# A change to a kernel

A Trainium2 kernel in raw Bass. Each change is traced through the code before it is run; then its result is given, and at the end why.

## The inputs

From the reference program:

~~~python
D_MODEL = 2048
BATCH = 1
SEQ = 512
DEPTH = 1
HG_HEADS = 8
HG_HEAD_DIM = 128
HG_WIDTH = HG_HEADS * HG_HEAD_DIM
ML_HEADS = 4
ML_QK_DIM = 128
ML_V_DIM = 256
ML_QK_WIDTH = ML_HEADS * ML_QK_DIM
ML_V_WIDTH = ML_HEADS * ML_V_DIM
ML_CONV = 4
CHUNK = 64
D_FF = 5632
FFN_CONV = 3
EPS = 1e-6
SPLIT_SIZES = (HG_WIDTH, HG_WIDTH, HG_WIDTH, HG_WIDTH, 2 * ML_QK_WIDTH, ML_V_WIDTH, ML_V_WIDTH, ML_HEADS, ML_HEADS, D_MODEL, D_MODEL)
IN_WIDTH = sum(SPLIT_SIZES)
FG_OFFSET = sum(SPLIT_SIZES[:8])
kernel_name = "hybrid_hgrn2_mlstm_convffn_block"
_drawn_inputs = setup_inputs
def setup_inputs(seed: int = 0) -> dict:
    key = jax.random.key(seed)
    ks = jax.random.split(key, 24)
    f32 = jnp.float32
    def nrm(k, shape, scale):
        return jax.random.normal(k, shape, f32) * scale
    def gains(k, shape):
        return 1.0 + nrm(k, shape, 0.05)
    b_in = nrm(ks[6], (DEPTH, IN_WIDTH), 0.02)
    b_in = b_in.at[:, FG_OFFSET:FG_OFFSET + ML_HEADS].add(jnp.linspace(3.0, 6.0, ML_HEADS, dtype=f32))
    return {
        "x": nrm(ks[0], (BATCH, SEQ, D_MODEL), 1.0),
        "norm_mix_pre": gains(ks[1], (DEPTH, D_MODEL)),
        "norm_mix_post": gains(ks[2], (DEPTH, D_MODEL)),
        "norm_ffn_pre": gains(ks[3], (DEPTH, D_MODEL)),
        "norm_ffn_post": gains(ks[4], (DEPTH, D_MODEL)),
        "w_in": nrm(ks[5], (DEPTH, D_MODEL, IN_WIDTH), D_MODEL ** -0.5),
        "b_in": b_in,
        "hg_lb_logits": nrm(ks[7], (DEPTH + 1, HG_WIDTH), 0.1),
        "hg_norm": gains(ks[8], (DEPTH, HG_WIDTH)),
        "ml_conv_w": nrm(ks[9], (DEPTH, ML_CONV, 2 * ML_QK_WIDTH), ML_CONV ** -0.5),
        "ml_conv_b": nrm(ks[10], (DEPTH, 2 * ML_QK_WIDTH), 0.02),
        "ml_norm": gains(ks[11], (DEPTH, ML_V_WIDTH)),
        "w_up_a": nrm(ks[12], (DEPTH, HG_WIDTH, D_MODEL), HG_WIDTH ** -0.5),
        "w_up_b": nrm(ks[13], (DEPTH, ML_V_WIDTH, D_MODEL), ML_V_WIDTH ** -0.5),
        "w_out": nrm(ks[14], (DEPTH, D_MODEL, D_MODEL), D_MODEL ** -0.5),
        "ffn_w_gate": nrm(ks[15], (DEPTH, D_MODEL, D_FF), D_MODEL ** -0.5),
        "ffn_w_up": nrm(ks[16], (DEPTH, D_MODEL, D_FF), D_MODEL ** -0.5),
        "ffn_conv_w": nrm(ks[17], (DEPTH, FFN_CONV, D_FF), FFN_CONV ** -0.5),
        "ffn_conv_b": nrm(ks[18], (DEPTH, D_FF), 0.02),
        "ffn_w_down": nrm(ks[19], (DEPTH, D_FF, D_MODEL), D_FF ** -0.5),
    }
def setup_inputs(seed=0):
    import zlib
    import numpy as np
    out = dict(_drawn_inputs(seed))
    spreads = {}
    factors = {'hg_lb_logits': 6.629, 'ml_conv_b': 6.63, 'ffn_conv_b': 4.901}
    for name, (base, spread) in spreads.items():
        noise = np.random.default_rng([zlib.crc32(name.encode()), seed]).standard_normal(out[name].shape)
        drawn = base * np.exp(spread * noise) if base else spread * noise
        out[name] = __import__('jax').numpy.asarray(drawn.astype(out[name].dtype))
    for name, factor in factors.items():
        out[name] = (out[name] * factor).astype(out[name].dtype)
    return out
~~~

## The kernel

This version passes the check below. Parts that the changes do not touch are left out, as marked.

~~~python
from contextlib import ExitStack
import concourse.bass as bass
from concourse import mybir
ALU = mybir.AluOpType
ACT = mybir.ActivationFunctionType
AX = mybir.AxisListType
F32 = mybir.dt.float32
F32R = mybir.dt.float32r
ds = bass.ds
P = 128
D = 2048
T = 512
KT = D // P
TT = T // P
CHUNK = 64
HG_H, HG_W = 8, 1024
ML_H, ML_V, ML_W = 4, 256, 1024
FF = 5632
FT = FF // P
FG = 4
EPS = 1e-6
SCALE = float(P) ** -0.5
# ... lines 23 to 29 stand in the diff
U_GA = U_Q + NU_Q
U_G = U_GA + NU_GA
U_QK = U_G + NU_G
U_V = U_QK + NU_QK
U_GB = U_V + NU_V
U_O = U_GB + NU_GB
U_UP = U_O + NU_O
U_OUT = U_UP + NU_UP
# ... lines 38 to 44 stand in the diff
PLB = 88
PHG = 104
PML = 112
PCB = 120
PCW = 128
# ... lines 50 to 52 left out
def build(nc, x, norm_mix_pre, norm_mix_post, norm_ffn_pre, norm_ffn_post, w_in, b_in, hg_lb_logits, hg_norm,
# ... lines 54 to 59 left out
    w_in_d, w_out_d, w_gate_d, w_up_d, w_down_d = map(ktiles, (w_in, w_out, ffn_w_gate, ffn_w_up, ffn_w_down))
# ... lines 61 to 64 left out
    with ExitStack() as ctx:
        def sb(name, shape, dt=F32):
            return ctx.enter_context(nc.sbuf_tensor(name, shape, dt))
        def sem(name):
            return ctx.enter_context(nc.semaphore(name))
        h_hi = sb("h_hi", [P, KT, T], F32R)
        h_lo = sb("h_lo", [P, KT, T], F32R)
        raw = sb("raw", [P, RING, U])
# ... lines 73 to 79 left out
        with nc.sbuf_tensor("arena", [P, ARENA], F32) as t:
# ... lines 81 to 91 left out
        def tiles(t):
# ... lines 93 to 95 left out
        def ar(kb, n):
            a = int(kb * KB)
            return arena[:, a:a + n]
# ... lines 99 to 133 left out
        m_a = ar(80, T)
        m_b = ar(82, T)
        m_sum = ar(84, 2 * T).rearrange("p (s t) -> p s t", s=2)
        x1 = ar(0, TT * D).rearrange("p (n d) -> p n d", n=TT)
        acc = ar(32, TT * D).rearrange("p (n d) -> p n d", n=TT)
        g_pre2 = ar(32, D)
        x_rows = ar(40, TT * D).rearrange("p (n d) -> p n d", n=TT)
        g_post = ar(72, D)
        junk2 = ar(80, D)
# ... lines 143 to 150 stand in the diff
        gbias = small[:, 72:73]
        cols = small[:, 128:176].rearrange("p (n k c) -> p n k c", n=TT, k=3)
        ss = small[:, 176:192]
        ms = small[:, 192:200]
        rstd = small[:, 200:208]
# ... lines 156 to 163 left out
        ps = ctx.enter_context(nc.psum_tensor("ps", [P, 8, 512], F32))
# ... lines 165 to 173 left out
        raw_loaded = [sem(f"raw_loaded{s}") for s in range(RING)]
        hi_ready = sem("hi_ready")
        lo_ready = sem("lo_ready")
        unit_done = sem("unit_done")
# ... lines 178 to 219 left out
        o_tok_done = sem("o_tok_done")
        o_evac = sem("o_evac")
        o_sq = sem("o_sq")
# ... lines 223 to 230 left out
        ff_hi = sem("ff_hi")
        ff_lo = sem("ff_lo")
        ff_chain = sem("ff_chain")
        dn_done = sem("dn_done")
# ... lines 235 to 241 stand in the diff
        def _(sp):
            def load(u, s, src):
                sp.wait_ge(lo_ready, u + 1)
                j, n = src.shape[1], src.shape[2]
                sp.dma_start(raw[:, s, :].rearrange("p (j n) -> p j n", j=j), src).then_inc(raw_loaded[s], 16)
                assert j * n == U
            def columns(first, units, w, c0, width=P):
                with sp.Fori(0, units // 2) as i:
# ... lines 250 to 255 left out
            def load_x(t):
                sp.wait_ge(xn_ready, t + 1)
                sp.dma_start(n_x[:, t % 2, :], x_d[t * P:(t + 1) * P, :]).then_inc(x_loaded[t % 2], 16)
# ... lines 259 to 261 left out
            sp.dma_start(n_gain, row_on_all(norm_mix_pre, 0, D)).then_inc(gain_loaded, 16)
# ... lines 263 to 272 left out
            columns(U_Q, NU_Q, w_in_d, C_Q)
            columns(U_GA, NU_GA, w_in_d, C_GA)
            columns(U_G, NU_G, w_in_d, C_G)
            columns(U_QK, NU_QK, w_in_d, C_QK)
            blocks(U_V, 2, w_in_d, C_V)
            columns(U_GB, NU_GB, w_in_d, C_GB)
            columns(U_O, NU_O, w_in_d, C_O)
            with sp.Fori(0, 8) as i:
# ... lines 281 to 294 stand in the diff
                    sp.dma_start(out_d[n * P:(n + 1) * P, a:b], acc[:, n, a:b]).then_inc(z_st, 16)
            sp.wait_ge(z_st, 16 * 2 * TT)
        @block.tensor
        def _(pe):
            pe.sem_inc(unit_done, RING)
            pe.sem_inc(turned, 8)
            for credit in (p_att, p_o1, b_p1):
                pe.sem_inc(credit, 1)
            def split_ready(u, part):
                if part == 0:
                    pe.wait_ge(hi_ready, u + 1)
                else:
                    pe.wait_ge(lo_ready, u + 1 + RING)
            def cm_unit(u, n, s, k_hi=h_hi, k_lo=h_lo):
# ... lines 309 to 311 left out
                for k in (k_hi, k_lo):
                    for j in range(KT):
                        pe.matmul(ps[:, 6 + s, :], w[0][:, j, :], k[:, j, :], start=(k is k_hi and j == 0), stop=False)
                split_ready(u, 1)
                for j in range(KT):
                    last = pe.matmul(ps[:, 6 + s, :], w[1][:, j, :], k_hi[:, j, :], start=False, stop=(j == KT - 1))
                last.then_inc(unit_done, 1)
            def cm_phase(first, n0, units):
# ... lines 320 to 328 stand in the diff
                        tok = slice(n * P, n * P + P)
                        pe.matmul(ps[:, b0 + n, :], k_hi[:, j0 + j, tok], w[0][:, j, :], start=(first and j == 0), stop=False)
                        pe.matmul(ps[:, b0 + n, :], k_hi[:, j0 + j, tok], w[1][:, j, :], start=False, stop=False)
# ... lines 332 to 338 stand in the diff
                for q in range(4):
                    if between:
                        between(q)
                    split_ready(u0 + q, 0)
                    split_ready(u0 + q, 1)
                    tm_products(0, q % 2, h_hi, h_lo, 4 * q, 4, q == 0, q == 3,
                                lambda n: pe.wait_ge(evac, e0 + n + 1), done)
            pe.wait_ge(consts, 2)
            def turn_tokens(rows, t, banks):
                pe.wait_ge(xn_ready, 2 + t + 1)
                for g in range(4):
                    pe.wait_ge(h_lo_ready, 4 * t + g + 1)
                    for k in range(4):
                        mm = pe.transpose(ps[:, banks[g], k * P:(k + 1) * P], rows[:, (4 * g + k) * P:(4 * g + k + 1) * P],
                                          ident[:, :])
                    mm.then_inc(turned, 1)
            def first_units(n, q):
# ... lines 356 to 360 left out
                for j in range(4):
                    for a, b in ((h_hi, 0), (h_hi, 1), (h_lo, 0)):
                        mm = pe.matmul(ps[:, n, :], a[:, 4 * q + j, tok], w[b][:, j, :],
                                       start=(q == 0 and j == 0 and a is h_hi and b == 0), stop=False)
                if n == TT - 1:
                    mm.then_inc(unit_done, 1)
# ... lines 367 to 387 left out
            with pe.Fori(0, TT) as i:
# ... lines 389 to 395 left out
                for h in range(HG_H):
                    mm = pe.matmul(hA_[:, h, :], ki[:, h, :], qd[:, h, :], start=True, stop=True)
# ... lines 398 to 400 left out
                for h in range(HG_H):
                    mm = pe.matmul(hT_[:, h, :], ke0[:, h, :], v_hg[:, ds(i, 1), h * P:(h + 1) * P], start=True, stop=True)
# ... lines 403 to 408 left out
                for h in range(HG_H):
                    mm = pe.matmul(hO_[0:CHUNK, h, :], qd[:, h, 0:CHUNK], sa[:, h, :], start=False, stop=False,
                                   skip_group_check=True)
                mm.then_inc(p_o0, 1)
                for h in range(HG_H):
                    mm = pe.matmul(hA_[:, h, :], ke1[:, h, :], v_hg[:, ds(i, 1), h * P:(h + 1) * P], start=True, stop=True)
# ... lines 415 to 417 left out
                for h in range(HG_H):
                    mm = pe.matmul(hO_[CHUNK:P, h, :], qd[:, h, CHUNK:P], sb_[:, h, :], start=False, stop=True,
# ... lines 420 to 423 left out
                for h in range(HG_H):
                    mm = pe.transpose(hT_[:, h, :], on[:, h, :], ident[:, :])
# ... lines 426 to 431 left out
            for k, (a, b) in enumerate(((wg_hi, h_hi), (wg_hi, h_lo), (wg_lo, h_hi))):
                for j in range(KT):
                    mm = pe.matmul(ps[:, 4, :], a[:, j, :], b[:, j, :], start=(k == 0 and j == 0), stop=(k == 2 and j == KT - 1))
            mm.then_inc(gates_done, 1)
            tm_block(U_V, tok_evac, 8, tok_done)
            def cols_of_rows(q):
                if q == 1:
                    pe.wait_ge(r_e, 3)
                    for n in range(TT):
                        for k, row in enumerate((row_a, row_w, row_r3)):
                            mm = pe.transpose(ps[:, 4, 12 * n + 4 * k:12 * n + 4 * k + 4], row[:, n * P:(n + 1) * P],
# ... lines 443 to 450 left out
            with pe.Fori(0, TT) as i:
# ... lines 452 to 462 left out
                for h in range(ML_H):
                    mm = pe.matmul(mR[:, h, :], ident[0:ML_H, h:h + 1].broadcast_to([ML_H, P]), row_r2[:, ds(i * P, P)], start=True, stop=True)
                mm.then_inc(b_p1, 1)
# ... lines 466 to 480 left out
                for h in range(ML_H):
                    pe.matmul(mN[0:CHUNK, h, :], qst[:, h, 0:CHUNK], ca[:, h, :], start=False, stop=False,
                              skip_group_check=True)
                    mm = pe.matmul(ps[0:CHUNK, 3, DEN(h)], qst[:, h, 0:CHUNK], nstate[:, h:h + 1], start=False,
                                   stop=False, skip_group_check=True)
                mm.then_inc(b_n0, 1)
# ... lines 487 to 492 left out
                for h in range(ML_H):
                    pe.matmul(mN[CHUNK:P, h, :], qst[:, h, CHUNK:P], cb[:, h, :], start=False, stop=True,
                              skip_group_check=True)
                    mm = pe.matmul(ps[CHUNK:P, 3, DEN(h)], qst[:, h, CHUNK:P], nstate[:, 4 + h:5 + h], start=False,
                                   stop=True, skip_group_check=True)
                mm.then_inc(b_n1, 1)
                unit(2)
                pe.wait_ge(b_hn, i + 1)
                for h in range(8):
                    mm = pe.transpose(mOT[:, 4 * (h % 2) + h // 2, :], hm8[:, h, :], ident[:, :])
                mm.then_inc(b_ot, 1)
# ... lines 504 to 507 left out
            with pe.Fori(0, 4) as i:
                for h in range(2):
                    pe.wait_ge(up_evac, 2 * i + h + 1)
                    for s, (y_h, y_l) in enumerate(((ya_hi, ya_lo), (yb_hi, yb_lo))):
                        if s == 1:
                            pe.wait_ge(y_lo, 1 + 16)
                            pe.wait_ge(cm_evac, N_O + NU_O + 2)
                        u = U_UP + 4 * i + 2 * h + s
                        w = [t[:, s, :].rearrange("p (j n) -> p j n", j=8) for t in (w_hi, w_lo)]
                        for a, (wk, yk) in enumerate(((0, y_h), (0, y_l), (1, y_h))):
                            if a != 1:
                                split_ready(u, wk)
                            for d in range(2):
                                for j in range(8):
                                    mm = pe.matmul(ps[:, 4 * h + 2 * s + d, :], w[wk][:, j, d * P:(d + 1) * P], yk[:, j, :],
# ... lines 523 to 529 stand in the diff
                split_ready(u, 0)
                split_ready(u, 1)
                pe.wait_ge(h_lo_ready, 4 + 16 + 8 * n + 8)
                w = [t[:, s, :].rearrange("p (j n) -> p j n", j=KT) for t in (w_hi, w_lo)]
                tok = slice(n * 2 * P, (n + 1) * 2 * P)
                for a, b in ((0, h_hi), (0, h_lo), (1, h_hi)):
                    for j in range(KT):
                        mm = pe.matmul(ps[:, 4 + s, tok], w[a][:, j, :], b[:, j, tok],
# ... lines 538 to 549 stand in the diff
                    pe.wait_ge(dn_evac, 16 * i + (12, 12, 16, 16)[f])
                    for s in range(2):
                        w = [t[:, s, :].rearrange("p (j n) -> p j n", j=KT) for t in (w_hi, w_lo)]
                        split_ready(u0 + 2 * f + s, 0)
                        for k in (h_hi, h_lo):
                            for j in range(KT):
                                pe.matmul(ps[:, bank + s, :], w[0][:, j, :], k[:, j, :], start=(k is h_hi and j == 0), stop=False)
                        split_ready(u0 + 2 * f + s, 1)
# ... lines 558 to 565 stand in the diff
                    w = [t[:, d % 2, :].rearrange("p (j n) -> p j n", j=FG) for t in (w_hi, w_lo)]
                    if d == 0:
# ... lines 568 to 587 stand in the diff
        def _(act):
            for s_, n in ((cm_evac, 2), (a_o, 1), (a_ot, 1), (b_otc, 1), (o_evac, 4)):
                act.sem_inc(s_, n)
            act.sem_inc(gate_stored, 16)
            def split_hi(u, rnd, s):
                act.wait_ge(raw_loaded[s], 16 * rnd + 16)
                act.wait_ge(unit_done, u + 1)
                act.copy(w_hi[:, s, :], raw[:, s, :]).then_inc(hi_ready, 1)
            def turned_hi(t, banks, groups=range(4)):
                for g in groups:
                    act.wait_ge(turned, 8 + 4 * t + g + 1)
                    n = t % TT
                    act.copy(h_hi[:, 4 * g:4 * g + 4, n * P:(n + 1) * P],
                             ps[:, banks[g], :].rearrange("p (k t) -> p k t", k=4)).then_inc(h_hi_ready, 1)
            for t in range(TT):
                act.wait_ge(x_loaded[t % 2], 16 * (t // 2) + 16)
                act.wait_ge(ms_ready, t + 1)
                act.activation(n_junk, n_x[:, t % 2, :], ACT.Square, accum_out=ss[:, 0:1]).then_inc(sq_done, 1)
# ... lines 606 to 616 left out
            def columns(first, units, evac):
                un = units_of(first, 2)
                with act.Fori(0, units // 2) as i:
                    for s in range(2):
                        split_hi(*un(i, s + 1))
                        act.wait_ge(unit_done, first + 2 * i + s + 1 + RING)
# ... lines 623 to 642 left out
            def gate_unit(i, k, u0, n0, tmp, which):
                m = 4 * i + k
                act.wait_ge(unit_done, u0 + m + 1 + RING)
# ... lines 646 to 717 left out
            def ml_step(i, last):
# ... lines 719 to 726 left out
                act.activation(ml_sq, ml_h, ACT.Square).then_inc(b_sq, 1)
# ... lines 728 to 738 left out
            columns(U_O, NU_O, gating(ACT.Sigmoid, 48, yb_hi, 8))
            un_up = units_of(U_UP, 2)
            with act.Fori(0, 8) as i:
                split_hi(*un_up(i, 1))
                split_hi(*un_up(i, 2))
                for d in range(2):
# ... lines 745 to 757 stand in the diff
                for n in range(TT):
# ... lines 759 to 788 stand in the diff
                for f in range(FG):
                    bank = (4, 6, 0, 2)[f]
                    if not (first and f == 0):
                        split_hi(*un_ff(i, 2 * f + 1))
                    act.wait_ge(unit_done, u0 + 2 * f + 1 + RING)
                    act.wait_ge(ff_conv, FG * i + f + 1)
                    act.copy(ff_pad[:, 0, 2:2 + T], ps[:, bank, :]).then_inc(ff_gate, 1)
                    split_hi(*un_ff(i, 2 * f + 2))
                    act.wait_ge(ff_conv, FG * i + f + 2)
                    act.activation(ff_c, ff_c, ACT.Gelu_apprx_tanh).then_inc(ff_gelu, 1)
# ... lines 799 to 820 stand in the diff
            pool.memset(neg_half, -0.5).then_inc(mem_zero, 1)
            pool.wait_ge(consts, 1)
            pool.affine_select(out=ident[:, :], in_=ident[:, :], compare_op=ALU.not_equal, fill=1.0, base=0,
                               pattern=[[-1, P]], channel_multiplier=1).then_inc(consts, 1)
# ... lines 825 to 827 left out
            rows = [(0, PB, tile_rows(b_in[:, 0:C_IG])), (0, PB_GATES, tile_rows(b_in[:, C_GA:C_GA + 2 * D])),
# ... lines 829 to 882 left out
            pool.wait_ge(mg_used, 2 + 8)
            pool.wait_ge(m_lo, 1 + KT)
            pool.dma_start(g_post, row_on_all(norm_mix_post, 0, D)).then_inc(gp_loaded, 16)
            for n in range(TT):
# ... lines 887 to 893 stand in the diff
                else:
                    pool.wait_ge(ms_ready, 1 + TT + n + 1)
                    power(1, 4 + n).then_inc(rstd_ready, 1)
            pool.wait_ge(sq_done, 2 * TT)
            pool.memset(ff_pad[:, 0, 0:2], 0.0).then_inc(z_free, 1)
# ... lines 899 to 910 stand in the diff
                          (y_mul, 2), (y_lo, 1), (qk_conv_s, 1), (b_ms, 1), (b_h, 1), (mg_used, 2), (up_evac, 2),
                          (ff_conv, 1), (dn_evac, 16)):
                dve.sem_inc(s_, n)
            def split_lo(u, rnd, s):
                dve.wait_ge(hi_ready, u + 1)
                dve.tensor_tensor(w_lo[:, s, :], raw[:, s, :], f32(w_hi[:, s, :]), ALU.subtract).then_inc(lo_ready, 1)
# ... lines 917 to 924 left out
            def row_ms(t, total, a):
                dve.wait_ge(sq_done, t + 1)
                dve.tensor_scalar(ms[:, a:a + 1], total, 1.0 / D, EPS, ALU.mult, ALU.add).then_inc(ms_ready, 1)
            def row_scale(t, src, gain, to, a):
                dve.wait_ge(rstd_ready, t + 1)
                dve.scalar_tensor_tensor(out=to, in0=src, scalar=rstd[:, a:a + 1], in1=gain, op0=ALU.mult,
                                         op1=ALU.mult).then_inc(xn_ready, 1)
            def turned_lo(t, banks):
                n = t % TT
                for g in range(4):
                    dve.wait_ge(h_hi_ready, 4 * t + g + 1)
                    rows, tok = slice(4 * g, 4 * g + 4), slice(n * P, (n + 1) * P)
                    dve.tensor_tensor(h_lo[:, rows, tok], ps[:, banks[g], :].rearrange("p (k t) -> p k t", k=4),
                                      f32(h_hi[:, rows, tok]), ALU.subtract).then_inc(h_lo_ready, 1)
# ... lines 939 to 956 left out
            def f_affine(h, s, i):
                dve.wait_ge(cm_evac, N_F + h + 3)
                dve.tensor_scalar(flat(f_all, h), flat(f_all, h), omlb[:, ds(h, 1)], lb[:, ds(h, 1)], ALU.mult,
                                  ALU.add).then_inc(f_ready, 1)
# ... lines 961 to 1136 left out
            def ml_step(i, last):
# ... lines 1138 to 1152 left out
                dve.tensor_tensor(hd, mKQ, hd, ALU.mult).then_inc(b_sc, 1)
# ... lines 1154 to 1158 left out
                dve.tensor_scalar(den[:, 0:4], ps[:, 3, 0:4], -1.0, None, ALU.mult).then_inc(b_den, 1)
# ... lines 1160 to 1166 left out
                dve.tensor_tensor(heads(ml_h, ML_H), mN, den[:, 4:8].unsqueeze(2).broadcast_to([P, ML_H, ML_V]),
                                  ALU.mult).then_inc(b_h, 1)
# ... lines 1169 to 1171 left out
                dve.tensor_reduce(ss[:, 0:4], heads(ml_sq, ML_H), AX.X, ALU.add).then_inc(b_den, 1)
                dve.wait_ge(b_den, 5 * i + 5)
                dve.tensor_scalar(ms[:, 0:4], ss[:, 0:4], 1.0 / ML_V, EPS, ALU.mult, ALU.add).then_inc(b_ms, 1)
                dve.wait_ge(b_r, i + 1)
                dve.tensor_tensor(heads(ml_h, ML_H), heads(ml_h, ML_H),
                                  rstd[:, 0:4].unsqueeze(2).broadcast_to([P, ML_H, ML_V]), ALU.mult).then_inc(b_hn, 1)
# ... lines 1178 to 1185 left out
            def merge(i, j, s):
                split_lo(U_UP + 2 * j + 1, U_UP // 2 + j, 1)
                split_lo(U_UP + 2 * j + 2, U_UP // 2 + j + 1, 0)
                dve.wait_ge(unit_done, U_UP + 2 * j + 2 + RING)
                dve.wait_ge(mg_loaded[s], 32 * i + 32)
                for d in range(2):
# ... lines 1192 to 1199 left out
                    dve.tensor_tensor(m_sum[:, d, :], m_a, m_b, ALU.add).then_inc(m_ready, 1)
                    dve.wait_ge(m_hi, 2 * j + d + 1)
                    dve.tensor_tensor(flat(h_lo, 2 * j + d), m_sum[:, d, :], f32(flat(h_hi, 2 * j + d)),
                                      ALU.subtract).then_inc(m_lo, 1)
                dve.sem_inc(mg_used, 1)
            dve.sem_inc(m_lo, 1)
            with dve.Fori(0, 4) as i:
                for s in range(2):
# ... lines 1208 to 1214 stand in the diff
                for q in range(4):
                    split_lo(*un_out(i, q + 1))
                dve.wait_ge(gp_loaded, 16)
                for n in range(TT):
                    out_evac(i, n)
            for q in range(4):
                split_lo(*un_out(3, q + 1))
            def mix_ms(n):
                out_evac(3, n)
                then(dve.tensor_reduce(ms[:, n:n + 1], ss[:, 4 * n:4 * n + 4], AX.X, ALU.add))
                dve.tensor_scalar(ms[:, n:n + 1], ms[:, n:n + 1], 1.0 / D, EPS, ALU.mult, ALU.add).then_inc(r_ms, 1)
            def x1_rows(n):
                dve.wait_ge(r_pow, n + 1)
                dve.wait_ge(o_evac, 4 + 12 + n + 1)
                dve.scalar_tensor_tensor(out=x1[:, n, :], in0=x1[:, n, :], scalar=rstd[:, n:n + 1], in1=x_rows[:, n, :],
                                         op0=ALU.mult, op1=ALU.add).then_inc(r_x1, 1)
            def x1_norm(n):
                row_ms(TT + n, ss2[:, n:n + 1], 4 + n)
                row_scale(TT + n, x1[:, n, :], g_pre2, x_rows[:, n, :], 4 + n)
            t_banks = (6, 7, 0, 1)
# ... lines 1235 to 1250 stand in the diff
            turned_lo(TT + 2, t_banks)
            turned_lo(TT + 3, t_banks)
            un_ff = units_of(U_FF, FF_UNITS)
            def mlp_step(i, first=False, last=False):
                u0 = U_FF + FF_UNITS * i
                for f in range(FG):
                    bank = (4, 6, 0, 2)[f]
                    t = FG * i + f
                    if not (first and f == 0):
                        split_lo(*un_ff(i, 2 * f + 1))
                    split_lo(*un_ff(i, 2 * f + 2))
                    dve.wait_ge(ff_gate, t + 1)
                    dve.tensor_scalar(ff_c, ff_pad[:, 0, 2:2 + T], prm[:, ds(PFW1 + FT + t, 1)], prm[:, ds(PFB + t, 1)],
                                      ALU.mult, ALU.add).then_inc(ff_chain, 1)
                    dve.wait_ge(ff_chain, 2 * t + 1)
                    dve.scalar_tensor_tensor(out=ff_c, in0=ff_pad[:, 0, 1:1 + T], scalar=prm[:, ds(PFW1 + t, 1)], in1=ff_c,
                                             op0=ALU.mult, op1=ALU.add).then_inc(ff_chain, 1)
                    dve.wait_ge(ff_chain, 2 * t + 2)
                    dve.scalar_tensor_tensor(out=ff_c, in0=ff_pad[:, 0, 0:T], scalar=prm[:, ds(PFW0 + t, 1)], in1=ff_c,
                                             op0=ALU.mult, op1=ALU.add).then_inc(ff_conv, 1)
                    dve.wait_ge(ff_gelu, t + 1)
                    dve.wait_ge(unit_done, u0 + 2 * f + 2 + RING)
                    dve.tensor_tensor(ff_v, ps[:, bank + 1, :], ff_c, ALU.mult).then_inc(ff_mul, 1)
                    dve.wait_ge(ff_hi, t + 1)
# ... lines 1275 to 1282 stand in the diff
                            dve.wait_ge(dn_done, 3 * (4 * i + d) + n + 1)
                        else:
                            dve.wait_ge(unit_done, u0 + 2 * FG + d + 1 + RING)
                        part = acc[:, n, 512 * d:512 * d + 512]
                        if first:
# ... lines 1288 to 1313 stand in the diff
            mlp_step(0, first=True)
            dve.wait_ge(dn_evac, 16 * 2)
            with dve.Fori(1, FF_STEPS - 1) as i:
# ... lines 1317 to 1323 stand in the diff
_OUT_SHAPE = (1, T, D)
def kernel(**inputs):
    import numpy as np
    import concourse.bacc as bacc
# ... lines 1328 to 1338 left out
~~~

## The check

Each version is built for the chip and then run in the instruction-level simulator with its race detector on. The run must end, and the outputs must be finite and agree with the reference within bounds. A version can fail by a data race, a semaphore race, a deadlock, NaN or inf, wrong values, a read of memory that it has not written, or a refusal by the build. The simulator fills memory that was never written with NaN and refuses most reads of bytes that still belong to an earlier tile.

## Change 1, to the kernel above

~~~diff
--- before.py
+++ after.py
@@ -23,7 +23,7 @@
 C_Q, C_F, C_I, C_G, C_QK, C_V, C_O, C_IG, C_GA, C_GB = 0, 1024, 2048, 3072, 4096, 5120, 6144, 7168, 7176, 9224
 U = 2048
 RING = 2
-NU_F, NU_Q, NU_I, NU_GA, NU_G, NU_QK, NU_V, NU_GB, NU_O, NU_UP, NU_OUT = 8, 8, 8, 16, 8, 8, 8, 16, 8, 16, 16
+NU_F, NU_Q, NU_I, NU_GA, NU_G, NU_QK, NU_V, NU_GB, NU_O, NU_UP, NU_OUT = 8, 8, 8, 16, 8, 8, 8, 16, 8, 16, 20
 U_I = 0
 U_F = U_I + NU_I
 U_Q = U_F + NU_F
@@ -38,7 +38,8 @@
 U_FF = U_OUT + NU_OUT
 FF_UNITS = 3 * FG
 FF_STEPS = FT // FG
-UNITS = U_FF + FF_UNITS * FF_STEPS
+UNITS = U_FF + FF_UNITS * FF_STEPS + 4
+HALVES = ((0, 1), (2, 3))
 N_F, N_Q, N_GA, N_G, N_QK, N_GB, N_O = 0, 8, 16, 32, 40, 48, 64
 PB = 0
 PB_GATES = 56
@@ -143,8 +144,8 @@
         ff_pad = ar(80, 2 * (T + 2)).rearrange("p (s t) -> p s t", s=2)
         ff_c = ar(84.5, T)
         ff_v = ar(86.5, T)
-        z_gain = raw[:, 0, :]
-        z_junk = ar(80, 512)
+        z_gain = ar(80, D)
+        z_junk = ar(88.5, 512)
         lb = small[:, 0:8]
         omlb = small[:, 8:16]
         lb_t = small[:, 16:40]
@@ -235,7 +236,7 @@
         dn_evac = sem("dn_evac")
         gf_loaded = sem("gf_loaded")
         z_sq, z_ms, z_r, z_y, z_o, z_st = (sem(n) for n in ("z_sq", "z_ms", "z_r", "z_y", "z_o", "z_st"))
-        z_free, z_o0, z_sc = sem("z_free"), sem("z_o0"), sem("z_sc")
+        z_free, z_o0, z_sc, z_g = sem("z_free"), sem("z_o0"), sem("z_sc"), sem("z_g")
         block = ctx.enter_context(nc.Block())
         ZQ = D // 4
         @block.sync
@@ -281,14 +282,18 @@
                 load(U_UP + 2 * i, 0, up_a_d[:, :, ds(256 * i, 256)])
                 load(U_UP + 2 * i + 1, 1, up_b_d[:, :, ds(256 * i, 256)])
             blocks(U_OUT, 4, w_out_d, 0)
+            for q in range(4):
+                load(U_OUT + 16 + q, q % 2, w_out_d[:, 4 * q:4 * q + 4, 3 * 512:D])
             with sp.Fori(0, FF_STEPS) as i:
                 for f in range(FG):
                     load(U_FF + FF_UNITS * i + 2 * f, 0, w_gate_d[:, :, ds((FG * i + f) * P, P)])
                     load(U_FF + FF_UNITS * i + 2 * f + 1, 1, w_up_d[:, :, ds((FG * i + f) * P, P)])
                 for d in range(4):
                     load(U_FF + FF_UNITS * i + 2 * FG + d, d % 2, w_down_d[:, ds(FG * i, FG), 512 * d:512 * d + 512])
-            sp.wait_ge(lo_ready, UNITS - 1 + RING)
+            sp.wait_ge(ff_lo, FT)
             sp.dma_start(z_gain, row_on_all(norm_ffn_post, 0, D)).then_inc(gf_loaded, 16)
+            for d in range(4):
+                load(UNITS - 4 + d, d % 2, w_down_d[:, FT - FG:FT, 512 * d:512 * d + 512])
             for n in range(TT):
                 for a, b, done in ((0, ZQ, z_o0), (ZQ, D, z_o)):
                     sp.wait_ge(done, n + 1)
@@ -320,9 +325,9 @@
                 with pe.Fori(0, units // 2) as i:
                     for s in range(2):
                         cm_unit(first + 2 * i + s, n0 + 2 * i + s, s)
-            def tm_products(b0, s, k_hi, k_lo, j0, nj, first, last, before, done):
+            def tm_products(b0, s, k_hi, k_lo, j0, nj, first, last, before, done, tiles=range(TT)):
                 w = [t[:, s, :].rearrange("p (j n) -> p j n", j=nj) for t in (w_hi, w_lo)]
-                for n in range(TT):
+                for n in tiles:
                     if first:
                         before(n)
                     for j in range(nj):
@@ -332,7 +337,7 @@
                         mm = pe.matmul(ps[:, b0 + n, :], k_lo[:, j0 + j, tok], w[0][:, j, :], start=False,
                                        stop=(last and j == nj - 1))
                     if last:
-                        mm.then_inc(done if n < TT - 1 else unit_done, 1)
+                        mm.then_inc(done if n != tiles[-1] else unit_done, 1)
                 if not last:
                     mm.then_inc(unit_done, 1)
             def tm_block(u0, evac, e0, done, between=None):
@@ -523,7 +528,7 @@
                                                    start=(a == 0 and j == 0), stop=(a == 2 and j == 7))
                         mm.then_inc(unit_done, 1)
             pe.wait_ge(up_evac, 2 + 7)
-            with pe.Fori(0, 4) as i:
+            with pe.Fori(0, 3) as i:
                 tm_block(U_OUT + 4 * i, o_evac, 4 * i, o_tok_done, lambda q: pe.wait_ge(m_lo, 1 + 4 * (q + 1)))
             def first_hidden(n, s):
                 u = U_FF + s
@@ -538,12 +543,23 @@
                                        start=(n == 0 and j == 0 and a == 0 and b is h_hi), stop=False, skip_group_check=True)
                 if n:
                     mm.then_inc(unit_done, 1)
-            for n in range(TT):
+            for half, tiles in enumerate(HALVES):
+                for q in range(4):
+                    u = U_OUT + 12 + 4 * half + q
+                    split_ready(u, 0)
+                    split_ready(u, 1)
+                    tm_products(0, q % 2, h_hi, h_lo, 4 * q, 4, q == 0, q == 3,
+                                lambda n: pe.wait_ge(o_evac, 12 + n + 1), o_tok_done, tiles)
+                    if half == 1 and q == 2:
+                        for n in HALVES[0]:
+                            turn_tokens(x_rows[:, n, :], TT + n, (6, 7, 0, 1))
+            first_hidden(0, 0)
+            first_hidden(0, 1)
+            for n in HALVES[1]:
                 turn_tokens(x_rows[:, n, :], TT + n, (6, 7, 0, 1))
-                if n % 2:
-                    first_hidden(n // 2, 0)
-                    first_hidden(n // 2, 1)
-            def mlp_step(i, first=False):
+            first_hidden(1, 0)
+            first_hidden(1, 1)
+            def mlp_step(i, first=False, halves=None):
                 u0 = U_FF + FF_UNITS * i
                 for f in range(1 if first else 0, FG):
                     bank = (4, 6, 0, 2)[f]
@@ -558,8 +574,10 @@
                         for j in range(KT):
                             mm = pe.matmul(ps[:, bank + s, :], w[1][:, j, :], h_hi[:, j, :], start=False, stop=(j == KT - 1))
                         mm.then_inc(unit_done, 1)
-                for d in range(4):
-                    u = u0 + 2 * FG + d
+                parts = halves or (tuple(range(TT)),)
+                for part, d in ((part, d) for part in range(len(parts)) for d in range(4)):
+                    u = u0 + 2 * FG + 4 * part + d
+                    tiles = parts[part]
                     split_ready(u, 0)
                     split_ready(u, 1)
                     b0 = 4 if d % 2 == 0 else 0
@@ -568,20 +586,21 @@
                         pe.wait_ge(ff_mul, FG * i + 2)
                         for j in range(FG):
                             pe.wait_ge(ff_lo, FG * i + j + 1)
-                            for n in range(TT):
+                            for n in tiles:
                                 tok = slice(n * P, n * P + P)
                                 pe.matmul(ps[:, b0 + n, :], act_hi[:, j, tok], w[0][:, j, :], start=(j == 0), stop=False)
                                 pe.matmul(ps[:, b0 + n, :], act_hi[:, j, tok], w[1][:, j, :], start=False, stop=False)
                                 mm = pe.matmul(ps[:, b0 + n, :], act_lo[:, j, tok], w[0][:, j, :], start=False, stop=(j == FG - 1))
                                 if j == FG - 1:
-                                    mm.then_inc(dn_done if n < TT - 1 else unit_done, 1)
+                                    mm.then_inc(dn_done if n != tiles[-1] else unit_done, 1)
                     else:
                         tm_products(b0, d % 2, act_hi, act_lo, 0, FG, True, True,
-                                    lambda n: pe.wait_ge(dn_evac, 16 * (i + 1) + 4 * (d - 2) + n + 1) if d >= 2 else None, dn_done)
+                                    lambda n: pe.wait_ge(dn_evac, 16 * (i + 1) + len(tiles) * (4 * part + d - 2)
+                                                         + n - tiles[0] + 1) if d >= 2 else None, dn_done, tiles)
             mlp_step(0, True)
             with pe.Fori(1, FF_STEPS - 1) as i:
                 mlp_step(i)
-            mlp_step(FF_STEPS - 1)
+            mlp_step(FF_STEPS - 1, halves=HALVES)
         def units_of(first, per):
             return lambda i, k: (first + per * i + k, first // 2 + (per // 2) * i + k // 2, k % 2)
         @block.scalar
@@ -745,13 +764,19 @@
                     act.wait_ge(m_ready, 2 * i + d + 1)
                     act.copy(h_hi[:, ds(2 * i + d, 1), :].rearrange("p a t -> p (a t)"), m_sum[:, d, :]).then_inc(m_hi, 1)
             un_out = units_of(U_OUT, 4)
-            def out_square(i, n):
-                if n < TT - 1:
+            def out_square(i, n, halves=False):
+                if halves:
+                    if n % 2 == 0:
+                        act.wait_ge(o_tok_done, 9 + n // 2 + 1)
+                    else:
+                        act.wait_ge(unit_done, U_OUT + 12 + 4 * (n // 2 + 1) + RING)
+                elif n < TT - 1:
                     act.wait_ge(o_tok_done, 3 * i + n + 1)
                 else:
                     act.wait_ge(unit_done, U_OUT + 4 * i + 4 + RING)
-                act.wait_ge(o_evac, 4 * i + n + 4)
+                act.wait_ge(o_sq, 4 * i + n + 1)
                 act.activation(junk2[:, 0:512], ps[:, n, :], ACT.Square, accum_out=ss[:, ds(4 * n + i, 1)]).then_inc(o_sq, 1)
+            act.sem_inc(o_sq, 1)
             with act.Fori(0, 3) as i:
                 for q in range(4):
                     split_hi(*un_out(i, q + 1))
@@ -759,30 +784,42 @@
                     out_square(i, n)
             def x1_square(n):
                 act.wait_ge(r_x1, n + 1)
-                act.wait_ge(o_sq, 15 if n == 0 else 16)
+                act.wait_ge(o_sq, 1 + 12 + 2 * (n // 2) + 2)
                 if n:
                     act.wait_ge(sq_done, TT + n)
                 act.activation(junk2, x1[:, n, :], ACT.Square, accum_out=ss2[:, n:n + 1]).then_inc(sq_done, 1)
             for q in range(4):
                 split_hi(*un_out(3, q + 1))
             t_banks = (6, 7, 0, 1)
-            for n in range(TT - 1):
-                out_square(3, n)
+            out_square(3, 0, True)
+            out_square(3, 1, True)
+            split_hi(*un_out(4, 1))
             x1_square(0)
-            out_square(3, TT - 1)
-            turned_hi(TT, t_banks, (0, 1))
+            split_hi(*un_out(4, 2))
+            split_hi(*un_out(4, 3))
             x1_square(1)
-            turned_hi(TT, t_banks, (2, 3))
+            turned_hi(TT, t_banks)
             turned_hi(TT + 1, t_banks)
-            split_hi(U_FF + 1, U_FF // 2, 1)
+            split_hi(*un_out(4, 4))
+            out_square(3, 2, True)
+            out_square(3, 3, True)
+            split_hi(*un_out(4, 5))
             x1_square(2)
             x1_square(3)
             turned_hi(TT + 2, t_banks)
             turned_hi(TT + 3, t_banks)
             un_ff = units_of(U_FF, FF_UNITS)
+            def final_squares(half, d):
+                for k, n in enumerate(HALVES[half]):
+                    count = 8 * half + 2 * d + k
+                    act.wait_ge(dn_evac, 16 * FF_STEPS + count + 1)
+                    if count:
+                        act.wait_ge(z_sq, count)
+                    act.activation(z_junk, acc[:, n, 512 * d:512 * d + 512], ACT.Square,
+                                   accum_out=ss[:, 4 * n + d:4 * n + d + 1]).then_inc(z_sq, 1)
             def final_scale(n):
                 act.wait_ge(z_r, n + 1)
-                act.wait_ge(z_y, 4)
+                act.wait_ge(z_g, 6 * (n // 2) + 2)
                 act.activation(acc[:, n, 0:ZQ], acc[:, n, 0:ZQ], ACT.Copy, scale=rstd[:, n:n + 1]).then_inc(z_sc, 1)
             def mlp_step(i, first=False, last=False):
                 u0 = U_FF + FF_UNITS * i
@@ -799,22 +836,21 @@
                     act.wait_ge(ff_mul, FG * i + f + 1)
                     act.copy(act_hi[:, f, :], ff_v).then_inc(ff_hi, 1)
                 for d in range(4):
-                    if not (last and d == 3):
-                        split_hi(*un_ff(i, 2 * FG + d + 1))
+                    split_hi(*un_ff(i, 2 * FG + d + 1))
                     if last:
-                        for n in range(TT):
-                            act.wait_ge(dn_evac, 16 + 16 * i + 4 * d + n + 1)
-                            if d or n:
-                                act.wait_ge(z_sq, 4 * d + n)
-                            act.activation(z_junk, acc[:, n, 512 * d:512 * d + 512], ACT.Square,
-                                           accum_out=ss[:, 4 * n + d:4 * n + d + 1]).then_inc(z_sq, 1)
-                            if d == 3 and n:
-                                final_scale(n - 1)
+                        final_squares(0, d)
             mlp_step(0, first=True)
             with act.Fori(1, FF_STEPS - 1) as i:
                 mlp_step(i)
             mlp_step(FF_STEPS - 1, last=True)
-            final_scale(TT - 1)
+            for d in range(4):
+                if d < 3:
+                    split_hi(*un_ff(FF_STEPS - 1, 2 * FG + d + 5))
+                final_squares(1, d)
+                if d < 2:
+                    final_scale(d)
+            final_scale(2)
+            final_scale(3)
         @block.gpsimd
         def _(pool):
             pool.memset(ident[:, :], 0.0).then_inc(consts, 1)
@@ -887,7 +923,7 @@
                 pool.wait_ge(o_evac, 4 + 2 * n + 1)
                 pool.dma_start(x_rows[:, n, :], x_d[n * P:(n + 1) * P, :]).then_inc(x2_loaded, 16)
             pool.dma_start(g_pre2, row_on_all(norm_ffn_pre, 0, D)).then_inc(x2_loaded, 16)
-            for what, n in (("mix", 0), ("mix", 1), ("x1", 0), ("mix", 2), ("mix", 3), ("x1", 1), ("x1", 2), ("x1", 3)):
+            for what, n in (("mix", 0), ("mix", 1), ("x1", 0), ("x1", 1), ("mix", 2), ("mix", 3), ("x1", 2), ("x1", 3)):
                 if what == "mix":
                     pool.wait_ge(r_ms, n + 1)
                     power(1, n).then_inc(r_pow, 1)
@@ -899,12 +935,25 @@
             def final_add(n):
                 pool.wait_ge(z_sc, n + 1)
                 pool.tensor_tensor(acc[:, n, 0:ZQ], acc[:, n, 0:ZQ], x1[:, n, 0:ZQ], ALU.add).then_inc(z_o0, 1)
-            for n in range(TT):
+            def final_gain(half, d):
+                for k, n in enumerate(HALVES[half]):
+                    pool.wait_ge(z_sq, 8 * half + 2 * d + k + 1)
+                    part = slice(512 * d, 512 * d + 512)
+                    pool.tensor_tensor(acc[:, n, part], acc[:, n, part], z_gain[:, part], ALU.mult).then_inc(z_g, 1)
+            def final_power(n):
                 pool.wait_ge(z_ms, n + 1)
                 power(1, n).then_inc(z_r, 1)
-                if n:
-                    final_add(n - 1)
-            final_add(TT - 1)
+            pool.wait_ge(gf_loaded, 16)
+            for d in range(3):
+                final_gain(0, d)
+            for n in range(2):
+                final_power(n)
+                final_add(n)
+                final_gain(1, n)
+            final_gain(1, 2)
+            for n in HALVES[1]:
+                final_power(n)
+                final_add(n)
         @block.vector
         def _(dve):
             for s_, n in ((lo_ready, RING), (xn_ready, 2), (h_lo_ready, 4), (tok_evac, 4), (ms_ready, 1), (v_ms, 1),
@@ -1208,7 +1257,7 @@
                     merge(i, 2 * i + s, s)
             un_out = units_of(U_OUT, 4)
             def out_evac(i, n):
-                dve.wait_ge(o_sq, 4 * i + n + 1)
+                dve.wait_ge(o_sq, 1 + 4 * i + n + 1)
                 dve.tensor_tensor(x1[:, n, ds(512 * i, 512)], ps[:, n, :], g_post[:, ds(512 * i, 512)], ALU.mult)\
                     .then_inc(o_evac, 1)
             with dve.Fori(0, 3) as i:
@@ -1235,16 +1284,20 @@
             dve.wait_ge(x2_loaded, 16 * (TT + 1))
             mix_ms(0)
             x1_rows(0)
+            split_lo(*un_out(4, 1))
             mix_ms(1)
             x1_norm(0)
+            split_lo(*un_out(4, 2))
             x1_rows(1)
-            mix_ms(2)
-            mix_ms(3)
+            split_lo(*un_out(4, 3))
             x1_norm(1)
             turned_lo(TT, t_banks)
             turned_lo(TT + 1, t_banks)
+            split_lo(*un_out(4, 4))
+            mix_ms(2)
             x1_rows(2)
-            split_lo(U_FF + 1, U_FF // 2, 1)
+            split_lo(*un_out(4, 5))
+            mix_ms(3)
             x1_norm(2)
             x1_rows(3)
             x1_norm(3)
@@ -1275,8 +1328,10 @@
                     dve.tensor_tensor(act_lo[:, f, :], ff_v, f32(act_hi[:, f, :]), ALU.subtract).then_inc(ff_lo, 1)
                     dve.wait_ge(ff_lo, t + 1)
                 for d in range(4):
-                    if not (last and d == 3):
-                        split_lo(*un_ff(i, 2 * FG + d + 1))
+                    split_lo(*un_ff(i, 2 * FG + d + 1))
+                    if last:
+                        down_half(0, d)
+                        continue
                     b0 = 4 if d % 2 == 0 else 0
                     for n in range(TT):
                         if n < TT - 1:
@@ -1288,26 +1343,27 @@
                             dve.tensor_copy(part, ps[:, b0 + n, :]).then_inc(dn_evac, 1)
                         else:
                             dve.tensor_tensor(part, part, ps[:, b0 + n, :], ALU.add).then_inc(dn_evac, 1)
-                        if last and d == 3 and n:
-                            final_rows(n - 1)
-                    if last and d == 1:
-                        final_gain(0)
-                    if last and d == 2:
-                        final_gain(1)
-                        final_gain(2)
-            def final_gain(d, tiles=range(TT)):
-                for n in tiles:
-                    dve.wait_ge(z_sq, 4 * d + n + 1)
-                    dve.wait_ge(gf_loaded, 16)
-                    part = acc[:, n, 512 * d:512 * d + 512]
-                    dve.tensor_tensor(part, part, z_gain[:, 512 * d:512 * d + 512], ALU.mult).then_inc(z_y, 1)
+            def down_tile(half, d, k):
+                if k == 0:
+                    dve.wait_ge(dn_done, 12 * (FF_STEPS - 1) + 4 * half + d + 1)
+                else:
+                    dve.wait_ge(unit_done, UNITS - 8 + 4 * half + d + 1 + RING)
+                n = HALVES[half][k]
+                part = acc[:, n, 512 * d:512 * d + 512]
+                dve.tensor_tensor(part, part, ps[:, (4 if d % 2 == 0 else 0) + n, :], ALU.add).then_inc(dn_evac, 1)
+            def down_half(half, d):
+                down_tile(half, d, 0)
+                down_tile(half, d, 1)
             def final_rows(n):
-                dve.wait_ge(z_sq, 12 + n + 1)
+                dve.wait_ge(z_sq, 8 * (n // 2) + 6 + n % 2 + 1)
                 then(dve.tensor_reduce(ms[:, n:n + 1], ss[:, 4 * n:4 * n + 4], AX.X, ALU.add))
                 dve.tensor_scalar(ms[:, n:n + 1], ms[:, n:n + 1], 1.0 / D, EPS, ALU.mult, ALU.add).then_inc(z_ms, 1)
-                final_gain(3, (n,))
+                part = acc[:, n, 3 * 512:D]
+                dve.wait_ge(gf_loaded, 16)
+                dve.tensor_tensor(part, part, z_gain[:, 3 * 512:D], ALU.mult).then_inc(z_y, 1)
                 dve.wait_ge(z_r, n + 1)
-                dve.wait_ge(z_y, 12 + n + 1)
+                dve.wait_ge(z_y, n + 1)
+                dve.wait_ge(z_g, 6 * (n // 2) + 6)
                 dve.scalar_tensor_tensor(out=acc[:, n, ZQ:D], in0=acc[:, n, ZQ:D], scalar=rstd[:, n:n + 1],
                                          in1=x1[:, n, ZQ:D], op0=ALU.mult, op1=ALU.add).then_inc(z_o, 1)
             dve.wait_ge(z_free, 1)
@@ -1317,7 +1373,16 @@
                 mlp_step(i)
                 dve.wait_ge(dn_evac, 16 * (i + 2))
             mlp_step(FF_STEPS - 1, last=True)
-            final_rows(TT - 1)
+            for d in range(4):
+                if d < 3:
+                    split_lo(*un_ff(FF_STEPS - 1, 2 * FG + d + 5))
+                    if d < 2:
+                        final_rows(d)
+                    down_half(1, d)
+            down_tile(1, 3, 0)
+            final_rows(2)
+            down_tile(1, 3, 1)
+            final_rows(3)
 _INS = ["x", "norm_mix_pre", "norm_mix_post", "norm_ffn_pre", "norm_ffn_post", "w_in", "b_in", "hg_lb_logits", "hg_norm",
         "ml_conv_w", "ml_conv_b", "ml_norm", "w_up_a", "w_up_b", "w_out", "ffn_w_gate", "ffn_w_up", "ffn_conv_w",
         "ffn_conv_b", "ffn_w_down"]
~~~

### Trace

1. Hunks in order.
 - `NU_OUT` 16→20; `UNITS` gains 4; `HALVES` is new.
 - `z_gain` moves from `raw` to arena 80 to 88 KB, `z_junk` to 88.5 to 90.5 KB; semaphore `z_g`.
 - SP: four more w_out loads; the gain DMA now waits on `ff_lo`; four more w_down loads.
 - PE: `tm_products` takes `tiles`; round 3 of w_out and the last down projection run in token halves; turns of tiles 0 and 1 move between units.
 - ACT: `out_square` waits on `o_sq` instead of `o_evac`; splits reordered; `final_squares`, `final_scale`.
 - Pool: power order; `final_gain` on three quarters; final adds.
 - DVE: `out_evac` threshold plus 1; reordered x1 work; `down_tile`, `final_rows`.

2. Unit numbers. `U_OUT` = 8+8+8+16+8+8+8+16+8+16 = 104, `U_FF` = 124, `UNITS` = 124+132+4 = 260. `un_out(4, 1)` gives (121, 60, 1); `un_out(4, 4)` gives (124, 62, 0); `un_out(4, 5)` gives (125, 62, 1), replacing the old explicit split of `U_FF + 1`. `un_ff(10, 12)` gives (256, 128, 0) and `un_ff(10, 13)` (257, 128, 1). Each round equals u//2 and each slot u%2. ACT and DVE both split 117 to 125 in order, then 126 onward. The extra loads use slots q%2 and d%2 with even bases 120 and 256, and 4·512 = 2048 = U.

3. PE w_out. Half 0 takes units 116 to 119, tiles 0 and 1, banks 0 and 1; half 1 units 120 to 123, banks 2 and 3. `o_tok_done` is 9 after three rounds, 10 after tile 0, 11 after tile 2; `9 + n // 2 + 1` asks 10 and 11. For n=1 `unit_done` is asked 122 (120 units + 2); for n=3, 126. Both match. `o_evac` starts at 4, so `12 + n + 1` asks that evacuation (2, n) be done.

4. Do the early turns clobber anything? They follow unit 122 and write banks 6, 7, 0, 1, while the open groups sit in 2 and 3. Banks 0 and 1 are free since `xn_ready` for tile 0 comes after `mix_ms(1)` on DVE, and `out_evac` follows the square. The copies write `h_hi`/`h_lo` tokens 0 to 255; unit 123 reads `tok` of tiles 2 and 3 only. Half 0's matmuls precede the transposes on PE, and the Trainium skill's tensor page says matmuls complete in program order. No byte is shared.

5. Deadlock in this stretch? DVE: mix_ms(0), x1_rows(0), lo 121, mix_ms(1), x1_norm(0), lo 122, x1_rows(1), lo 123, x1_norm(1), turned. ACT: squares 0 and 1, hi 121, x1_square(0), hi 122, hi 123, x1_square(1), turned. hi 122 needs unit 120, whose lo was split before `mix_ms(0)`. hi 123 needs unit 121, split after x1_rows(0). x1_square(1) needs x1_rows(1), which needs lo 122, which needs hi 122: earlier on ACT. Pool order mix0, mix1, x1-0, x1-1 matches DVE's `r_ms` and `ms_ready` order. PE turns need unit 122 and `xn_ready` 7 and 8, all reachable. hi 124 needs unit 122. Unit 123 then gives `o_tok_done` 11, square 2, mix_ms(2), x1_rows(2) with pool's mix 2, lo 125, `first_hidden(0, ...)`. `first_hidden(0)` needs `h_lo_ready` 28 = 4+16+8, given by the two turned tiles. It moves on throughout.

6. The removed `o_evac` wait in `out_square` ordered writes of `junk2`. Now `o_sq` begins with one `sem_inc`, and `4 * i + n + 1` means all prior squares have ended. `x1_square(0)` asks 15 = 1+12+2, `x1_square(2)` asks 17. Does x1_square(1), writing `junk2`, race with out_square(3,2), whose wait of 15 is already met? Between them ACT runs `turned_hi(TT + 1)`, waiting on PE's turn of tile 1, which waits on `xn_ready` 8, which comes from x1_norm(1), which waits on `sq_done` TT+2. The chain orders them. `out_evac`'s `1 + 4 * i + n + 1` matches square (i, n), so ACT and DVE do not meet in one bank.

7. `z_gain` over `ff_pad`, `ff_c` and `ff_v`. The DMA waits `ff_lo` ≥ 44. The last `act_lo` subtraction follows `ff_hi` 44 (ACT's read of `ff_v`), which follows `ff_mul` 44 (read of `ff_c`), which follows gelu and the conv reads of `ff_pad`. All readers are done. The SP queue reaches that wait after load 255, needing lo 253; DVE gives it without needing the gain. `z_junk` ends at 90.5 KB; the `ARENA` value is left out, so its bound cannot be read.

8. Last down, PE. Part 0 uses banks 4, 5 and 0, 1; part 1 banks 6, 7 and 2, 3. `ff_mul` ≥ 42 frees 4 to 7 and `ff_lo` 44 frees 0 to 3. Part 0, d=2 asks `dn_evac` 176+1, the first evacuation there. Part 1, d=2 asks 176+8+1 = 185, the evacuation of half 1 d=0. At d=3, n=3: 176+2·5+2 = 188, tile 3 of d=1. For middle steps `len(tiles)` is 4 and `part` 0, the old formula. DVE's `dn_done` 120+4·half+d+1 matches one increment per half and d; `unit_done` 252+4·half+d+3 matches.

9. Tail semaphores. Squares number 16: `8 * half + 2 * d + k`. Pool raises `z_g` to 6 in half 0, then 8, 10, 12. `final_scale` for tile 2 asks 8, covering column block 0; `final_rows(2)` asks 12, covering blocks 1 and 2, while DVE does block 3 under `z_y`. Each gain write waits for its square's read. Pool takes SBUF operands only, legal for `tensor_tensor`.

10. A cycle in the tail? `final_rows(0)` asks `z_sq` 7, `z_r` 1 and `z_g` 6; pool powers before `final_add(0)`. Then down_half(1,0), ACT squares 9 and 10, scale 0, add 0, gain(1,0), power 1, which frees `final_rows(1)`. DVE's lo 258 needs ACT's hi 258, which follows scale 0 and needs unit 256. Gain(1,1) and gain(1,2) need squares 12 and 14, neither behind row 2. `final_rows(2)` needs square 15 after `down_tile(1, 3, 0)`; square 16 follows `down_tile(1, 3, 1)`; ACT scale 2 follows it; add 2, power 3, row 3. It ends.

11. Stores wait on `z_o0` and `z_o` by tile, both incremented in tile order. `down_half` is bound before `mlp_step(...)` is called. The final reduction reads all four columns `ss[4n..4n+3]`, written by squares already counted.

12. No fault found. The riskiest access is the gain DMA over the FFN buffers, closed by `sp.wait_ge(ff_lo, FT)`; next is `junk2` reuse, closed through `xn_ready` and `turned`. The residual doubt is the unprinted arena size. The expected outcome is a pass.

Verdict before the run: it passes the check (chance of passing: 84 in 100).

### Result

The version passed the check.

## Why change 1 passed

A near version failed with a data race:

~~~text
RaceCondition: Single-core race (core 0)
WRITE(arena) without proper synchronization with prior op READ(arena) which is DVE instruction #1166, but this WRITE is only synchronized with DVE instructions through #1163. The current op is SDMA packets on HWDGE queue of SP (qSPDynamicHW) engines 0,1,2,3,4,5,6,7,8,9,10,11,12,13,14,15 (#265 on engine 0).
Prior Instruction I-9129 : DVE TensorTensor out=[dt.float32@arena_set+9728:[[23680, 128], [1, 512]]] in=[dt.float32@arena_set+9728:[[23680, 128], [1, 512]], dt.float32@arena_set+22016:[[23680, 128], [1, 512]]] op=AluOpType.mult  update:S[z_y]++1
[cut]
~~~

From that version to this one:

~~~diff
--- before.py
+++ after.py
@@ -291,8 +291,8 @@
                 for d in range(4):
                     load(U_FF + FF_UNITS * i + 2 * FG + d, d % 2, w_down_d[:, ds(FG * i, FG), 512 * d:512 * d + 512])
+            sp.wait_ge(ff_lo, FT)
+            sp.dma_start(z_gain, row_on_all(norm_ffn_post, 0, D)).then_inc(gf_loaded, 16)
             for d in range(4):
                 load(UNITS - 4 + d, d % 2, w_down_d[:, FT - FG:FT, 512 * d:512 * d + 512])
-            sp.wait_ge(ff_lo, FT)
-            sp.dma_start(z_gain, row_on_all(norm_ffn_post, 0, D)).then_inc(gf_loaded, 16)
             for n in range(TT):
                 for a, b, done in ((0, ZQ, z_o0), (ZQ, D, z_o)):
@@ -1360,4 +1360,5 @@
                 dve.tensor_scalar(ms[:, n:n + 1], ms[:, n:n + 1], 1.0 / D, EPS, ALU.mult, ALU.add).then_inc(z_ms, 1)
                 part = acc[:, n, 3 * 512:D]
+                dve.wait_ge(gf_loaded, 16)
                 dve.tensor_tensor(part, part, z_gain[:, 3 * 512:D], ALU.mult).then_inc(z_y, 1)
                 dve.wait_ge(z_r, n + 1)
~~~

The weakest place was the read of the relocated `z_gain` in `final_rows(0)`. The new `dve.wait_ge(gf_loaded, 16)` holds it: the DMA must land before DVE multiplies by `z_gain[:, 3 * 512:D]`. On the write side, `sp.wait_ge(ff_lo, FT)` keeps the DMA behind the last users of the FFN buffers.

The near message names this pair. Arena element 22016 is 20480 + 1536, which is block 3 of `z_gain`; 9728 is 8192 + 1536, `acc` tile 0, block 3. There SP issued the gain DMA after the loads up to unit 259, which need `lo_ready` 260, met by the low split of unit 257. DVE goes from that split straight into `final_rows(0)`: reduce, `tensor_scalar`, multiply. The counts #1163 and #1166 likely are that split and the multiply. The only wait before the multiply that concerns other engines was on `z_sq`; Pool's `gf_loaded` wait reached DVE only through the later `z_r` and `z_g` waits. The read and the DMA write were therefore unordered.

The DVE wait orders that read; either edit alone is not run. The rule comes from the message and the code. The Trainium skill's DMA page says data has landed only at the full completion count.

On a chip. No chip run of this version is shown, and a pass in the simulator leaves that open.

The trace in hindsight. Steps 3 to 6 and 8 to 10 carried the forecast, and their counts recompute: 122 and 126, 15 and 17, 177, 185 and 188, `z_g` 6 to 12.

Steps 7 and 12 closed only the write side of `z_gain`. Neither quoted `dve.wait_ge(gf_loaded, 16)` or Pool's `pool.wait_ge(gf_loaded, 16)`, so a check that separates this version from the racing one is absent.

Steps 7 and 12 left the arena size open, on a left-out line. The near message prints a row of 23680 elements, 92.5 KB, while `z_junk` ends at 90.5 KB, element 23168, so it fits, assuming the same arena in both versions.

To carry over. When a buffer filled by a late DMA is moved onto reused memory, check both sides: the DMA's wait for the old users, and, on every engine that reads it, that its first read is ordered behind the DMA's completion, as by a wait on the DMA's semaphore, directly or through another engine's chain.
